# A change to a kernel

A Trainium2 kernel in raw Bass. Each change is traced through the code before it is run; then its result is given, and at the end why.

## The inputs

From the reference program:

~~~python
D_MODEL = 1024
BATCH = 1
SEQ = 128
DEPTH = 2
DEC_BATCH = 1
DEC_SEQ = 512
PAST_LEN = 128
GRID_W = 64
BLOCK = 128
ROPE_BASE = 10000.0
EPS = 1e-6
N_Q_HEADS = 8
N_KV_HEADS = 2
HEAD_DIM = 64
ATT_Q = N_Q_HEADS * HEAD_DIM
ATT_KV = N_KV_HEADS * HEAD_DIM
N_RET_HEADS = 4
RET_DK = 128
RET_DV = 128
RET_W = N_RET_HEADS * RET_DK
N_MLP_GROUPS = 4
MLP_W = 512
MLP_GC = MLP_W // N_MLP_GROUPS
N_BRANCH = 3
IN_COLS = ATT_Q + 2 * ATT_KV + 4 * RET_W + 2 * MLP_W + N_BRANCH * D_MODEL
N_MOD = 6
N_EXPERTS = 16
N_EXPERT_GROUPS = 4
EXPERTS_PER_GROUP = N_EXPERTS // N_EXPERT_GROUPS
TOP_K = 2
EXPERT_FF = 512
MOE_BLOCK = 128
kernel_name = 'hybrid_diffusion_prefix_trunk_step'
~~~

The reference program's inputs, by name, type and shape:

~~~text
x_prompt: float32 [1, 128, 1024]
x_sample: float32 [1, 512, 1024]
cache_k: float32 [1, 2, 128, 2, 64]
cache_v: float32 [1, 2, 128, 2, 64]
state_ret_fwd: float32 [1, 2, 4, 128, 128]
state_ret_bwd: float32 [1, 2, 4, 128, 128]
c: float32 [1, 1024]
c_ctx: float32 [1024]
w_mod: float32 [2, 1024, 6144]
b_mod: float32 [2, 6144]
norm1: float32 [2, 1024]
norm2: float32 [2, 1024]
w_in: float32 [2, 1024, 6912]
q_norm: float32 [2, 64]
k_norm: float32 [2, 64]
ret_decay_fwd: float32 [2, 4]
ret_decay_bwd: float32 [2, 4]
ret_gn: float32 [2, 512]
mlp_norm: float32 [2, 512]
w_spatial: float32 [2, 4, 128, 128]
b_spatial: float32 [2, 4, 128]
w_att_o: float32 [2, 512, 1024]
w_ret_o: float32 [2, 512, 1024]
w_mlp_o: float32 [2, 512, 1024]
w_out: float32 [2, 1024, 1024]
w_router: float32 [1024, 16]
b_router: float32 [16]
w_gate: float32 [2, 16, 1024, 512]
w_up: float32 [2, 16, 1024, 512]
w_down: float32 [2, 16, 512, 1024]
~~~

## The kernel

This version passes the check below. Parts that the changes do not touch are left out, as marked.

~~~python
from contextlib import ExitStack
import numpy as np
import concourse.bass as bass
from concourse import mybir
F32 = mybir.dt.float32
U32 = mybir.dt.uint32
F32R = mybir.dt.float32r
ALU = mybir.AluOpType
ACT = mybir.ActivationFunctionType
AX = mybir.AxisListType
P = 128
D = 1024
KD = D // P
LAYERS = 2
NT = 5
NS = 4
PROMPT = NT - 1
T = NT * P
GRID_W = 64
EPS = 1e-6
HQ, HKV, DH = 8, 2, 64
# ... lines 22 to 25 left out
NE, NG, EPG = 16, 4, 4
FF = 512
NBLK = 26
NTAB = NBLK + 2
OVER_PAIRS = (NBLK - NE) // 2
HALF = 2048
RAW, HIGH = 9, 4
HALVES = 6 * NE
# ... lines 34 to 41 left out
def rope_table(dim):
# ... lines 43 to 45 left out
    half = dim // 2
# ... lines 47 to 52 left out
def shape_tables():
    i = np.arange(P, dtype=np.float32)
    row = np.broadcast_to(i, (P, P))
    col = row.T
# ... lines 57 to 67 left out
class Signal:
    def __init__(self, sem, per, before=0):
        self.sem, self.per, self.before = sem, per, before
    def at(self, l, n):
        return l * self.per + (self.before + n)
class Steps:
    def __init__(self, eng, sem):
        self.eng, self.sem, self.n = eng, sem, 0
    def mark(self, ins):
        ins.then_inc(self.sem, 1)
        self.n += 1
    def settle(self):
        self.eng.wait_ge(self.sem, self.n)
    def do(self, ins):
        self.mark(ins)
        self.settle()
def trunk(nc, I, O):
    with ExitStack() as ctx:
        def sem(name):
            return ctx.enter_context(nc.semaphore(name))
        def signal(name, per, before=0):
            return Signal(sem(name), per, before)
# ... lines 90 to 97 left out
        work = sb("work", 17664)
        hT = sb("hT", KD * T)
        branch = sb("branch", 3 * 4 * T)
        const = sb("const", PERSISTENT.shape[1])
        small = sb("small", 3900)
# ... lines 103 to 117 left out
        ps = ctx.enter_context(nc.psum_tensor("ps", [P, 8, 512], F32))
        def w_(a, n):
            return work[:, a:a + n]
        e_raw = [ring_lo[:, n * HALF:(n + 1) * HALF] if n < 8 else w_((n - 8) * HALF, HALF) for n in range(RAW)]
        slot = [ring_lo[:, s * SLOT:(s + 1) * SLOT] for s in range(4)] + [w_(0, SLOT), w_(SLOT, SLOT)]
        at = [0]
        def take(tensor, n):
            at[0] += n
            return tensor[:, at[0] - n:at[0]]
        ident = take(const, P)
        before = take(const, P)
# ... lines 129 to 134 left out
        token_id = take(const, NT)
        full_blocks = take(const, NT - 1)
        iota_b = take(const, NTAB)
        iota_s = take(const, P)
        assert at[0] == PERSISTENT.shape[1]
        at[0] = 0
# ... lines 141 to 153 left out
        st = take(small, 60)
        st2 = take(small, 60)
        bn = take(small, HR * 6)
        bna = take(small, HR * 2)
        negmax = take(small, 40)
        psums = take(small, 40)
        recip = take(small, 40)
# ... lines 161 to 166 stand in the diff
        retT = branch[:, 4 * T:8 * T].rearrange("p (c t) -> p c t", c=4)
        cmT = branch[:, 8 * T:12 * T].rearrange("p (c t) -> p c t", c=4)
        aux = branch[:, 4 * T:8 * T]
# ... lines 170 to 176 left out
        xin = sem("xin")
# ... lines 178 to 197 left out
        uses, use_of, slot_of, plan, expert_base = [0] * 6, {}, {}, [], {}
# ... lines 199 to 224 left out
        ssq1 = signal("ssq1", NT)
        rt_a = signal("roots", 17)
        ms_v = signal("mean_squares", 17)
        xn_v = signal("xn_ready", NT)
# ... lines 229 to 305 left out
        NB2 = 2 * OVER_PAIRS
# ... lines 307 to 313 left out
        eh_p = signal("half_product", HALVES)
# ... lines 315 to 319 left out
        ey_a = signal("expert_y", NE)
# ... lines 321 to 325 left out
        a_p = signal("gate_up", 2 * NB2)
        si_a = signal("silu_gate", NB2)
        hd_v = signal("hidden", NB2)
        ht_p = signal("hidden_turned", NB2)
        ht_v = signal("hiddenT", NB2)
# ... lines 331 to 340 stand in the diff
            if e < NE:
                turns += [("gate", e, 0), ("gate", e, 1), ("up", e, 0)]
# ... lines 343 to 346 left out
        def half_at(l, n):
            return half_in[n % RAW].sem, half_in[n % RAW].at(l, 16 * (n // RAW + 1))
        def w(eng, sig, l, n):
            eng.wait_ge(sig.sem, sig.at(l, n))
        def w_loop(eng, sig, value):
            eng.wait_ge(sig.sem, value)
            eng.sem_inc(waited, 1)
        def full_at(key):
            return 16 * (use_of[key] + 1)
        def last_read(key):
# ... lines 357 to 367 left out
            return sig.sem, sig.at(l, n)
        block = ctx.enter_context(nc.Block())
        @block.sync
        def _(sp):
            def load(s, src, nk, cols):
                sp.dma_start(slot[s][:, 0:nk * cols].rearrange("p (k c) -> p k c", k=nk), src).then_inc(full[s], 16)
            def rows(ap):
                return ap.rearrange("(k p) c -> p k c", p=P)
            def source(key):
                if key[0] == "mod":
                    g, j = divmod(key[2], 4)
                    return rows(I["w_mod"][key[1], 2 * P * j:2 * P * (j + 1), 2048 * g:2048 * (g + 1)]), 2, 2048
                l, name = key
                if name in ("o1", "o2"):
                    return rows(I["w_ret_o" if name == "o1" else "w_mlp_o"][l]), 4, D
                if name[:3] == "out":
                    h = int(name[3])
                    return rows(I["w_out"][l, :, 512 * h:512 * h + 512]), KD, 512
                c0 = {"q": 0, "kv": 512, "qr": C_QR, "kr": C_QR + 512, "vr": C_QR + 1024, "gr": C_QR + 1536,
                      "mu": C_MU, "mv": C_MU + 512}.get(name)
                if c0 is None:
                    c0 = C_GATE + D * int(name[1]) + 512 * int(name[2])
                cols = 256 if name == "kv" else 512
                return rows(I["w_in"][l, :, c0:c0 + cols]), KD, cols
# ... lines 392 to 400 left out
            def load_half(l, n):
                kind, e, h = turns[n]
                src = I[f"w_{kind}"][l, e]
                nk = 2 if kind == "down" else 4
                src = src[nk * P * h:nk * P * (h + 1), :]
# ... lines 406 to 414 stand in the diff
                        sp.wait_ge(*last_read((key[1], guest[s])))
                    held[s] = key
                    if key[1] == "o0":
# ... lines 418 to 426 left out
                for n in range(HALVES):
                    if n < 8:
                        sp.wait_ge(*last_read(held[n // 2]))
                    elif n < RAW:
                        w(sp, h2_out, l, 16 * NT)
                        w(sp, h2_p, l, NT)
# ... lines 433 to 441 stand in the diff
                            load(s, src, nk, cols)
                    with sp.Fori(1, OVER_PAIRS) as j:
                        for half in range(2):
                            e = sp.value_load(slots_u[0:1, bass.ds(2 * j + (E_OVER + half), 1)],
                                              min_val=0, max_val=NE - 1)
# ... lines 447 to 455 stand in the diff
        sq1 = w_(5120, D)
        zr = w_(0, NT * 3 * 512).rearrange("p (t i c) -> p t i c", t=NT, i=3)
        qT = w_(7680, 4 * T).rearrange("p (i t) -> p i t", i=4)
        kT = w_(10240, 768)
        zq = w_(11264, NT * 768).rearrange("p (t c) -> p t c", t=NT)
        prob = [w_(15104 + 640 * a, 640) for a in range(2)]
# ... lines 462 to 484 left out
        sq2 = w_(13824, D)
        h2 = w_(0, NT * D).rearrange("p (t d) -> p t d", t=NT)
        shift2 = [w_(5120, D), branch[:, 5120:6144]]
        gain2 = [w_(6144, D), branch[:, 6144:7168]]
# ... lines 489 to 495 stand in the diff
                        (branch[:, 6528:7040], branch[:, 7040:7552]))
            c = 8 * T + 512 + 1024 * (g - 1)
            return branch[:, c:c + 512], branch[:, c + 512:c + 1024]
        xb = [w_(8192 + D * b, D) for b in range(2)]
        xbT = [w_(10240 + D * b, D) for b in range(2)]
        sa = [w_(12288 + 512 * b, 512) for b in range(2)]
        hd = [w_(13312 + 512 * b, 512) for b in range(2)]
        hdT = [w_(14336 + 512 * b, 512) for b in range(2)]
        yb = [w_(15360 + D * b, D) for b in range(2)]
        y1 = [w_(5120 + D * t, D) for t in range(NT)]
        y2 = [w_(12288 + D * t, D) for t in range(NT)]
        gate2 = w_(10240, 2 * D).rearrange("p (s d) -> p s d", s=2)
        exb = [w_(10240 + D * b, D) for b in range(2)]
        ehd = w_(16384, FF)
        eyb = [branch[:, D * b:D * (b + 1)] for b in range(2)]
        zeros = branch[:, 8 * T:8 * T + 512]
        cond_rows = hT[0:16, 0:P]
        at[0] = 8 * T
        (r_sc, r_sel, r_mask, r_oh0, r_oh1, r_oh, r_tmp, r_masked) = (
            take(branch, NT * NE).rearrange("p (t e) -> p t e", t=NT) for _ in range(8))
# ... lines 516 to 523 left out
        r_wn = [take(branch, NT) for _ in range(2)]
# ... lines 525 to 536 left out
        def bank(b, n=512):
            return ps[:, b, 0:n]
# ... lines 539 to 546 left out
        def cond_of(tt):
            return 1 if tt == PROMPT else 0
# ... lines 549 to 551 left out
        def _(pe):
            def mm(out, lhsT, rhs, k, n):
                return pe.matmul(out, lhsT, rhs, start=(k == 0), stop=(k == n - 1))
            def mod_group(l, g, b):
                pe.wait_ge(bias_in[g], 16 * (l + 1))
                for k in range(KD):
                    key = ("mod", l, 4 * g + k // 2)
                    if k % 2 == 0:
                        pe.wait_ge(full[slot_of[key]], full_at(key))
# ... lines 561 to 576 left out
            for l in range(LAYERS):
# ... lines 578 to 671 left out
                def values(v):
# ... lines 673 to 679 left out
                    for c in range(nk):
                        for a in range(2):
                            kv = 640 + DH * a
# ... lines 683 to 900 left out
                for tt in range(NT):
                    out = ps[:, 1, tt * NE:(tt + 1) * NE]
                    for t2 in range(tt):
                        mm(out, ones, r_oh[:, t2, :], t2, tt + 1)
                    mm(out, before, r_oh[:, tt, :], tt, tt + 1)
                for tt in range(NT):
                    i = mm(ps[:, 1, 80:96], ones, r_oh[:, tt, :], tt, NT)
                i.then_inc(rk_p2.sem, 1)
# ... lines 909 to 915 stand in the diff
                    on = 0 if j is None else 1
                    pe.wait_ge(xb_in[b].sem, xb_in[b].at(l, 16 * ((n - b) // 2 + 1)) + (16 * j if on else 0))
                    if n >= 1:
                        pe.wait_ge(xt_a.sem, xt_a.at(l, n) + (2 * j if on else 0))
# ... lines 920 to 941 left out
                def half_product(n):
# ... lines 943 to 974 left out
                    i.then_inc(eh_p.sem, 1)
# ... lines 976 to 984 left out
                def pair(j, n0, u0):
# ... lines 986 to 988 left out
                    def gate(b):
                        pe.wait_ge(xt_a.sem, xt_a.at(l, n0 + b + 1) + 2 * j)
                        pe.wait_ge(y_a.sem, y_a.at(l, 2 * (n0 + b) - 2) + 4 * j)
# ... lines 992 to 1000 left out
                    def turn_h(b):
                        pe.wait_ge(hd_v.sem, hd_v.at(l, n0 + b + 1) + 2 * j)
# ... lines 1003 to 1005 left out
                    def down(b):
                        pe.wait_ge(ht_v.sem, ht_v.at(l, n0 + b + 1) + 2 * j)
                        wt = got(3 * b + 2)
                        for half in range(2):
                            if half == 0:
                                pe.wait_ge(y_a.sem, y_a.at(l, 2 * (n0 + b) - 1) + 4 * j)
# ... lines 1012 to 1014 left out
                            i.then_inc(y_p.sem, 1)
# ... lines 1016 to 1031 left out
                with pe.Else():
# ... lines 1033 to 1035 left out
                    pe.sem_inc(y_p.sem, 2 * OVER)
        @block.scalar
        def _(act):
            A = act.activation
# ... lines 1040 to 1043 left out
            act.sem_inc(y_a.sem, y_a.before)
# ... lines 1045 to 1047 left out
            A(scT, ps[:, 7, 0:16], ACT.Silu).then_inc(cond_s, 1)
            step = Steps(act, a_step)
            roots = [0]
            def root(l, ap):
                roots[0] += 1
                act.wait_ge(ms_v.sem, roots[0])
                A(ap, ap, ACT.Sqrt).then_inc(rt_a.sem, 1)
            def take_mods(l, g, b):
                act.wait_ge(mod_mm, l * NGRP + g + 1)
                rows = mod_area(l, g)[1]
                for j in range(4):
                    A(rows[32 * j:32 * j + 2, :], ps[32 * j:32 * j + 2, b, :], ACT.Copy).then_inc(mod_ev, 1)
            def square_in(tt):
                A(sq1, xr[:, tt, :], ACT.Square, accum_out=st[:, tt:tt + 1]).then_inc(ssq1.sem, 1)
            act.wait_ge(xin, 32)
            for tt in range(NT):
                if tt >= 1:
                    act.wait_ge(ssq1.sem, tt)
# ... lines 1066 to 1068 left out
            for l in range(LAYERS):
# ... lines 1070 to 1076 left out
                def take_z(g):
# ... lines 1078 to 1087 left out
                    A(dst, bank(4 + g % 4, n), ACT.Copy, scale=(float(P) ** -0.5 if retention_k else 1.0)
                      ).then_inc(z_a.sem, 1)
                w(act, mc_v, l, 2)
                if l > 0:
# ... lines 1092 to 1097 stand in the diff
                    if tt + 2 < NT:
                        modulate(tt + 2)
                w(act, aux_in, l, aux_in.per)
                step.do(A(lg, lg, ACT.Exp))
                step.do(A(lg, lg, ACT.Copy, scale=-1.0))
# ... lines 1103 to 1108 left out
                A(dec_chunk, lg, ACT.Exp, scale=float(P)).then_inc(dec_a.sem, 1)
# ... lines 1110 to 1113 left out
                def take_qk(tt):
# ... lines 1115 to 1118 left out
                    A(kT[:, k0:k0 + P], bank(2 + tt % 2, P), ACT.Copy).then_inc(qt_a.sem, 1)
# ... lines 1120 to 1131 left out
                def take_probs(u):
# ... lines 1133 to 1136 left out
                    A(probT[u % 2][:, 0:n], two(4)[:, 0:n], ACT.Copy).then_inc(pt_a.sem, 1)
                def take_att(v):
# ... lines 1139 to 1141 left out
                    A(attT[:, v % 4, tok(v // 4)], bank(6 + v % 2, P), ACT.Copy).then_inc(at_a.sem, 1)
# ... lines 1143 to 1156 left out
                A(sf_st[0], s_raw[:, 0:512], ACT.Copy).then_inc(st_a.sem, 1)
                A(sb_st[NS - 1], s_raw[:, 512:1024], ACT.Copy).then_inc(st_a.sem, 1)
                def take_ret(tt):
                    w(act, rt_p, l, tt + 1)
                    A(retT[:, :, tok(tt)], heads(bank(7)), ACT.Copy).then_inc(rt_ev.sem, 1)
                def silu_ret(tt):
                    w(act, gr_p, l, tt + 1)
                    A(sgr[tt], bank(gr_bank(tt)), ACT.Silu).then_inc(gr_a.sem, 1)
                def take_rk(tt):
# ... lines 1166 to 1168 left out
                    A(flat(rkT), bank(3), ACT.Copy).then_inc(rk_a.sem, 1)
# ... lines 1170 to 1184 left out
                def gelu(g):
                    w(act, m_p, l, g + 1)
                    A((gv if g < NT else gu)[:, g % NT, :], bank(g % 4), ACT.Gelu_apprx_tanh).then_inc(m_a.sem, 1)
                def take_cm(tt):
                    w(act, cm_p, l, tt + 1)
                    A(cmT[:, :, tok(tt)], heads(bank(6 + tt % 2)), ACT.Copy).then_inc(cm_a.sem, 1)
# ... lines 1191 to 1199 left out
                for n in range(24):
# ... lines 1201 to 1203 left out
                    A(in_halves(sg[n % 2]), halves(2 * (n % 2)), ACT.Sigmoid).then_inc(g_a.sem, 1)
                def take_h2(tt):
                    w(act, h2_p, l, tt + 1)
                    A(h2T[:, 0:4, tok(tt)], heads(bank(4 + 2 * (tt % 2))), ACT.Copy).then_inc(h2_a.sem, 1)
                for tt in range(NT):
# ... lines 1209 to 1211 left out
                    A(sq2, xh[:, tt, :], ACT.Square, accum_out=st[:, tt:tt + 1]).then_inc(ssq2.sem, 1)
# ... lines 1213 to 1217 left out
                A(flat(r_sc), bank(3, NT * NE), ACT.Sigmoid).then_inc(sc_a.sem, 1)
                if l + 1 < LAYERS:
                    take_mods(l + 1, 0, 4)
                def pair(j, n0):
                    def take_x(b, n):
                        act.wait_ge(xt_p.sem, xt_p.at(l, n + 1) + 2 * j)
                        A(xbT[b], ps[:, 0:2, :].rearrange("p b c -> p (b c)"), ACT.Copy).then_inc(xt_a.sem, 1)
                    def gate(b):
                        act.wait_ge(a_p.sem, a_p.at(l, 2 * (n0 + b) + 1) + 4 * j)
                        A(sa[b], bank(2 + b), ACT.Silu).then_inc(si_a.sem, 1)
                    def store(b):
# ... lines 1229 to 1236 stand in the diff
                    take_x(1, n0 + 1)
                    gate(1)
                    store(0)
                    take_x(0, n0 + 2)
                    store(1)
                def cast(n):
# ... lines 1243 to 1247 left out
                    A(e_high[n % HIGH], e_raw[n % RAW], ACT.Copy).then_inc(ec_a.sem, 1)
                def rows_high(e):
                    w(act, ex_p, l, e + 1)
                    A(ex_high[e % 2], ps[:, 0:2, :].rearrange("p b c -> p (b c)"), ACT.Copy).then_inc(ex_a.sem, 1)
                def hidden_high(e):
                    w(act, eq_p, l, e + 1)
                    A(eh_high, bank(4), ACT.Copy).then_inc(eq_a.sem, 1)
# ... lines 1255 to 1260 left out
                for n, (kind, e, h) in enumerate(turns):
                    if kind == "gate" and h == 1:
# ... lines 1263 to 1265 left out
                        A(ehd, bank(2), ACT.Silu).then_inc(es_a.sem, 1)
# ... lines 1267 to 1270 left out
                    if kind == "down" and h == 1:
                        b = e % 2
# ... lines 1273 to 1279 stand in the diff
                        cast(n + HIGH)
                n_over = act.value_load(slots_u[0:1, N_OVER:N_OVER + 1], min_val=0, max_val=9)
                for b in range(2):
                    w(act, ey_out[b], l, 16 * NE // 2)
                with act.If(n_over > 0):
                    w(act, xt_p, l, 1)
                    A(xbT[0], ps[:, 0:2, :].rearrange("p b c -> p (b c)"), ACT.Copy).then_inc(xt_a.sem, 1)
                    with act.Fori(0, OVER_PAIRS) as j:
                        pair(j, 0)
                with act.Else():
                    act.sem_inc(xt_a.sem, OVER + 1)
                    act.sem_inc(si_a.sem, OVER)
                    act.sem_inc(y_a.sem, 2 * OVER)
                    for b in range(2):
# ... lines 1294 to 1312 stand in the diff
            TT, TS, STT = V.tensor_tensor, V.tensor_scalar, V.scalar_tensor_tensor
            step = Steps(V, v_step)
            roots = [0]
            def inverse_root(ap, out, inv_n):
                roots[0] += 1
                TS(out=ap, in0=ap, scalar1=inv_n, scalar2=EPS, op0=ALU.mult, op1=ALU.add).then_inc(ms_v.sem, 1)
                V.wait_ge(rt_a.sem, roots[0])
                step.do(V.reciprocal(out, ap))
            def norm_in(l, tt):
                w(V, ssq1, l, tt + 1)
# ... lines 1323 to 1332 stand in the diff
                              bank(6).rearrange("p (c j r) -> p r j c", c=4, j=4)[:, 0:2]).then_inc(mc_v.sem, 1)
                step.settle()
                w(V, au_p, l, 2)
                V.tensor_copy(wsT, bank(5)).then_inc(ws_v.sem, 1)
                w(V, mc_v, l, 1)
                gains = modc[:, 0:32].rearrange("p (s m k) -> p s m k", s=2, m=2)[:, :, 1, :]
# ... lines 1339 to 1344 stand in the diff
                    for k in range(4, KD):
                        i = TS(out=h3[:, k, tok(tt)], in0=ps[:, 2 * (tt % 2) + 1, (k - 4) * P:(k - 3) * P],
                               scalar1=modc[:, c0 + KD + k:c0 + KD + k + 1], scalar2=modc[:, c0 + k:c0 + k + 1],
                               op0=ALU.mult, op1=ALU.add)
# ... lines 1349 to 1366 left out
                    high = slot_r[high_slot[name]]
                    V.tensor_copy(high, slot[s_]).then_inc(zh_v.sem, 1)
# ... lines 1369 to 1374 stand in the diff
                    split_h(tt)
                for tt in range(NT):
                    w(V, z_a, l, 2 * tt + 2)
                    step.do(TT(out=qk_tmp, in0=zq[:, tt, 0:640], in1=zq[:, tt, 0:640], op=ALU.mult))
                    step.do(V.tensor_reduce(st[:, tt * 10:tt * 10 + 10], qk_tmp.rearrange("p (h d) -> p h d", d=DH),
# ... lines 1380 to 1420 left out
                TT(out=dec_in, in0=dec_tmp[:, 0], in1=dec_tmp[:, 1], op=ALU.add).then_inc(dec_v.sem, 1)
# ... lines 1422 to 1431 left out
                def norm_probs(u):
# ... lines 1433 to 1435 left out
                    TS(out=prob[u % 2][:, 0:n], in0=prob[u % 2][:, 0:n], scalar1=recip[:, u:u + 1], scalar2=None,
                       op0=ALU.mult).then_inc(nm_v.sem, 1)
# ... lines 1438 to 1446 left out
                for n, (back, tt) in enumerate(STATES):
# ... lines 1448 to 1455 left out
                    TT(out=new, in0=st_tmp, in1=bank(n % 2), op=ALU.add).then_inc(kv_v.sem, 1)
# ... lines 1457 to 1465 left out
                for tt in range(NT):
                    w(V, in_p, l, tt + 1)
                    TT(out=inner[tt % 2], in0=heads(bank(4)), in1=dec_in, op=ALU.mult).then_inc(in_v.sem, 1)
# ... lines 1469 to 1488 left out
                    TT(out=o_tmp, in0=o_tmp, in1=sgr[tt], op=ALU.mult).then_inc(rn_v.sem, 1)
                V.tensor_copy(h_hi, hT[:, :]).then_inc(hh_v.sem, 1)
                def split_gate(n):
                    br, c = divmod(n, KD)
                    name = f"g{br}{c // 4}"
                    V.wait_ge(full[slot_of[l, name]], full_at((l, name)))
# ... lines 1495 to 1506 left out
                for tt in range(NT):
                    STT(out=gv[:, tt, :], in0=gv[:, tt, :], scalar=st2[:, tt:tt + 1], in1=mlp_gain, op0=ALU.mult,
                        op1=ALU.mult).then_inc(vn_v.sem, 1)
# ... lines 1510 to 1520 left out
                for n in range(24):
# ... lines 1522 to 1525 left out
                    if n < KD:
                        TT(out=in_halves(mixT[:, c, :]), in0=in_halves(sg[n % 2]), in1=prod, op=ALU.mult).then_inc(mix_v.sem, 1)
                    else:
                        w(V, mix_v, l, n)
                        step.do(TT(out=in_halves(mix_tmp), in0=in_halves(sg[n % 2]), in1=prod, op=ALU.mult))
                        TT(out=mixT[:, c, :], in0=mixT[:, c, :], in1=mix_tmp, op=ALU.add).then_inc(mix_v.sem, 1)
# ... lines 1532 to 1536 left out
                def residual(tt):
                    for half in range(2):
# ... lines 1539 to 1544 left out
                        TT(out=xh[:, tt, cs], in0=xh[:, tt, cs], in1=out_tmp, op=ALU.add).then_inc(x_v.sem, 1)
                def norm_mid(tt):
                    cond = cond_of(tt)
# ... lines 1548 to 1551 left out
                    TT(out=h2[:, tt, :], in0=h2[:, tt, :], in1=shift2[cond], op=ALU.add).then_inc(h2_v.sem, 1)
# ... lines 1553 to 1604 left out
                TT(out=r_oh, in0=r_oh0, in1=r_oh1, op=ALU.add).then_inc(oh_v.sem, 1)
# ... lines 1606 to 1626 left out
                for n in range(2):
# ... lines 1628 to 1632 left out
                    for m in range(1, NT - 1):
                        step.do(STT(out=r_fl, in0=r_rank[n], scalar=full_blocks[:, m:m + 1], in1=r_fl, op0=ALU.is_ge,
                                    op1=ALU.add))
                    step.mark(STT(out=r_mod[n], in0=r_fl, scalar=-float(P), in1=r_rank[n], op0=ALU.mult, op1=ALU.add))
                    step.do(TT(out=r_ob, in0=r_ob, in1=r_ef[n], op=ALU.subtract))
                    step.do(TT(out=r_hi, in0=r_hi, in1=r_ob, op=ALU.mult))
# ... lines 1639 to 1647 stand in the diff
                for n in range(2):
                    step.do(V.tensor_copy(slots_u[:, DEST + NT * n:DEST + NT * n + NT], r_dest[n]))
                step.mark(V.tensor_copy(slots_u[:, N_OVER:N_OVER + 1], run[:, NE - 1:NE]))
                step.do(TT(out=r_le, in0=run.unsqueeze(1).broadcast_to([P, OVER, NE]),
                           in1=iota_b[:, 0:OVER].unsqueeze(2).broadcast_to([P, OVER, NE]), op=ALU.is_le))
                step.do(V.tensor_reduce(r_eo, r_le, AX.X, ALU.add))
# ... lines 1654 to 1660 stand in the diff
                    for b in range(2):
                        V.wait_ge(si_a.sem, si_a.at(l, n0 + b + 1) + 2 * j)
                        V.wait_ge(a_p.sem, a_p.at(l, 2 * (n0 + b) + 2) + 4 * j)
                        TT(out=hd[b], in0=sa[b], in1=bank(4 + b), op=ALU.mult).then_inc(hd_v.sem, 1)
                        V.wait_ge(ht_p.sem, ht_p.at(l, n0 + b + 1) + 2 * j)
# ... lines 1666 to 1680 left out
                for n, (kind, e, h) in enumerate(turns):
# ... lines 1682 to 1685 left out
                    if kind == "up" and h == 1:
                        w(V, es_a, l, e + 1)
                        w(V, eh_p, l, n + 1)
                        TT(out=ehd, in0=ehd, in1=bank(3), op=ALU.mult).then_inc(ed_v.sem, 1)
# ... lines 1690 to 1695 left out
                    with V.Fori(0, OVER_PAIRS) as j:
                        pair(j, 0)
# ... lines 1698 to 1715 stand in the diff
            G = pool
            def load_bias(l, g):
# ... lines 1718 to 1727 left out
            def spread(out, ap):
                return G.dma_start(out, ap.partition_broadcast(P))
# ... lines 1730 to 1733 left out
            def layer_inputs(l):
                for out, nm in ((qk_gain[:, 0:DH], "q_norm"), (qk_gain[:, DH:2 * DH], "k_norm"),
                                (ret_gain, "ret_gn"), (mlp_gain, "mlp_norm"), (lg[:, 0:4], "ret_decay_fwd"),
                                (lg[:, 4:8], "ret_decay_bwd")):
                    spread(out, I[nm][l]).then_inc(aux_in.sem, 16)
# ... lines 1739 to 1749 left out
            G.dma_start(xr[:, 0:NS, :], I["x_sample"].rearrange("o (t p) d -> p (o t) d", p=P)).then_inc(xin, 16)
            G.dma_start(xr[:, PROMPT, :], I["x_prompt"].rearrange("o p d -> (o p) d")).then_inc(xin, 16)
# ... lines 1752 to 1755 left out
            G.wait_ge(full[slot_of["mod", 0, 2]], full_at(("mod", 0, 2)))
            layer_inputs(0)
            for l in range(LAYERS):
                def mod_row_of(cond, m):
                    return mod_dram[l, cond, m, :]
                if l == 0:
                    G.wait_ge(xin, 32)
                else:
                    w(G, cb_v, l - 1, NT)
                G.dma_start(x_dram.rearrange("(t p) d -> p t d", p=P), xr).then_inc(xs_out.sem, 16)
# ... lines 1766 to 1775 left out
                for tt in range(NT):
                    w(G, z_p, l, 4 * NT + tt + 1)
                    for n in range(2):
                        high = h_high[n].rearrange("p (k t) -> p k t", k=4)[:, :, tok(tt)]
                        low = h_lo.rearrange("p (k t) -> p k t", k=KD)[:, 4 * n:4 * n + 4, tok(tt)]
                        G.tensor_tensor(out=h3[:, 4 * n:4 * n + 4, tok(tt)], in0=high.bitcast(F32),
                                        in1=low.bitcast(F32), op=ALU.add).then_inc(hr_g.sem, 1)
# ... lines 1783 to 1785 left out
                if l == 0:
                    G.memset(zeros, 0.0).then_inc(zeroed, 1)
                    G.wait_ge(zeroed, 2)
                    for half in range(2):
                        G.dma_start(y_dram[NE * P:NBLK * P, half * 512:half * 512 + 512].rearrange("(b p) d -> p b d", p=P),
                                    zeros.unsqueeze(1).broadcast_to([P, OVER, 512])).then_inc(y_zero, 16)
# ... lines 1792 to 1798 left out
                for n, (back, tt) in enumerate(STATES):
                    if n >= 2:
                        w(G, kv_p, l, n - 1)
                    G.tensor_tensor(out=heads(kdec[n % 2]), in0=heads(zr[:, tt, 1, :]),
                                    in1=dec_k[:, 4 * back:4 * back + 4].unsqueeze(2).broadcast_to([P, HR, P]),
                                    op=ALU.mult).then_inc(kd_g.sem, 1)
# ... lines 1805 to 1817 left out
                for cond in range(2):
                    spread(gate1[:, cond, :], mod_row_of(cond, 2)).then_inc(res_in.sem, 16)
                w(G, g_p, l, 24)
                spread(shift2[0], mod_row_of(0, 3)).then_inc(mod2_in.sem, 16)
                spread(gain2[0], mod_row_of(0, 4)).then_inc(mod2_in.sem, 16)
                spread(norm2_row, I["norm2"][l]).then_inc(mod2_in.sem, 16)
                G.dma_start(xh, x_dram.rearrange("(t p) d -> p t d", p=P)).then_inc(res_in.sem, 16)
                w(G, o3_p, l, 24)
                spread(shift2[1], mod_row_of(1, 3)).then_inc(mod2p_in.sem, 16)
                spread(gain2[1], mod_row_of(1, 4)).then_inc(mod2p_in.sem, 16)
# ... lines 1828 to 1835 left out
                if l + 1 < LAYERS:
                    first_inputs(l + 1)
                    layer_inputs(l + 1)
                w(G, de_v, l, 1)
                w(G, tk_v, l, 1)
                w(G, h2_out, l, 16 * NT)
                def gather(b, col):
                    G.tensor_copy(slots_u[:, BLK_IDX + b:BLK_IDX + b + 1], slots_u[:, col]).then_inc(idx_g.sem, 1)
                def fetch(b):
                    G.indirect_dma_start(xb[b], None, h2_dram,
                                         bass.IndirectOffsetOnAxis(ap=slots_u[:, BLK_IDX + b:BLK_IDX + b + 1], axis=0)
                                         ).then_inc(xb_in[b].sem, 16)
# ... lines 1848 to 1854 left out
                for e in range(1, NE):
                    fetch_rows(e)
                def pair(j, n0):
                    w_loop(G, xt_p, xt_p.at(l, n0 + 1) + 2 * j)
                    for b, n in ((1, n0 + 1), (0, n0 + 2)):
                        gather(b, bass.ds(2 * j + (NE + n), 1))
                        w_loop(G, idx_g, idx_g.at(l, n + 1) + 2 * j)
                        fetch(b)
                n_over = G.value_load(slots_u[0:1, N_OVER:N_OVER + 1], min_val=0, max_val=9)
                w(G, ex_p, l, NE)
                with G.If(n_over > 0):
                    w(G, eh_p, l, HALVES)
# ... lines 1867 to 1870 left out
                        pair(j, 0)
                    for b in range(2):
                        w(G, xb_in[b], l, xb_in[b].per)
                    w(G, y_p, l, 2 * NB2)
                    for cond in range(2):
                        spread(gate2[:, cond, :], mod_row_of(cond, 5)).then_inc(g2_in.sem, 16)
                with G.Else():
                    G.sem_inc(idx_g.sem, OVER + 1)
                    for b in range(2):
                        G.sem_inc(xb_in[b].sem, xb_in[b].per)
                    for cond in range(2):
                        spread(gate2[:, cond, :], mod_row_of(cond, 5)).then_inc(g2_in.sem, 16)
                w(G, eh_p, l, HALVES)
                w(G, y_p, l, 2 * NB2)
                for b in range(2):
                    w(G, y_out[b], l, y_out[b].per)
                    w(G, ey_out[b], l, ey_out[b].per)
# ... lines 1888 to 1893 left out
                if l + 1 == LAYERS:
                    for tt in range(NT):
                        w(G, cb_v, l, tt + 1)
                        out = O["y_sample"][0, tok(tt), :] if tt < NS else O["y_prompt"][0]
                        G.dma_start(out, xr[:, tt, :]).then_inc(fin_out, 16)
            G.wait_ge(kv_out.sem, LAYERS * kv_out.per)
            G.wait_ge(st_out.sem, LAYERS * st_out.per)
# ... lines 1901 to 1907 left out
def kernel(**inputs):
# ... lines 1909 to 1919 left out
    for key, a in arrays.items():
        ins[key[3:-5]] = nc.dram_tensor(key, a.shape, _mybir.dt.from_np(a.dtype), kind="ExternalInput").ap()
# ... lines 1922 to 1926 left out
~~~

## The check

Each version is built for the chip and then run in the instruction-level simulator with its race detector on. The run must end, and the outputs must be finite and agree with the reference within bounds. A version can fail by a data race, a semaphore race, a deadlock, NaN or inf, wrong values, a read of memory that it has not written, or a refusal by the build. The simulator fills memory that was never written with NaN and refuses most reads of bytes that still belong to an earlier tile. The race detector takes semaphore waits and drains, with what follows from them, as order. Queue order serves between TensorE's matmuls and transposes, except in the row-tile case below; on another engine it does not order a compute instruction's write after an earlier compute instruction's read, whatever the distance. It also counts as data races, when nothing orders them, two engines on one PSUM bank and 32-partition quadrant, reads included; two matmuls from different row tiles of one tiling mode into one bank and quadrant; and two Pool instructions in which different Q7 cores both read or both write the same 16 partitions, the cores being counted from each operand's start partition. A wait on an engine's compute instruction covers its earlier compute instructions. Most reads of SBUF or PSUM bytes last written under another tensor's name are refused, padding included.

## Change 1, to the kernel above

~~~diff
--- before.py
+++ after.py
@@ -161,6 +161,7 @@
         scT = take(small, 16)
         mean_var = take(small, 2 * HR)
         v_cache = take(small, P)
+        slot_w = take(small, NTAB)
         assert at[0] <= 3900, at[0]
         xr = w_(0, NT * D).rearrange("p (t d) -> p t d", t=NT)
         attT = branch[:, 0:4 * T].rearrange("p (c t) -> p c t", c=4)
@@ -331,10 +332,10 @@
         y_p = signal("down", 2 * NB2)
         y_a = signal("y_ready", 2 * NB2, 3)
         y_out = [signal(f"y_out{b}", 16 * NB2 // 2, 16) for b in range(2)]
-        w0_a = signal("y1_weighted", NT)
         g2_in = signal("gate2_in", 32)
         yy_in = [signal(f"y_rows{t}_in", 32) for t in range(NT)]
         cb_v = signal("combined", NT)
+        ir_v = signal("x_inverse_root", NT - 1)
         fin_out = sem("fin_out")
         turns = []
         for e in range(NE + 1):
@@ -406,9 +407,13 @@
                 sp.dma_start(e_raw[n % RAW], src.rearrange("(p k) c -> p (k c)", k=nk)
                              ).then_inc(half_in[n % RAW].sem, 16)
             held = [None] * 6
+            early = [(l + 1, name) for l in range(LAYERS - 1) for name in ("q", "kv", "qr")]
             for key in plan:
                 if key[0] != "experts":
                     s = slot_of[key]
+                    if key in early:
+                        held[s] = key
+                        continue
                     if held[s] is not None:
                         sp.wait_ge(*last_read(held[s]))
                     if key[0] == "mod" and key[2] // 4 == 1 and s in guest:
@@ -433,9 +438,9 @@
                     else:
                         w(sp, eh_p, l, n - RAW + 1)
                     load_half(l, n)
-                w(sp, eh_p, l, HALVES)
                 n_over = sp.value_load(slots_u[0:1, N_OVER:N_OVER + 1], min_val=0, max_val=9)
                 with sp.If(n_over > 0):
+                    w(sp, eh_p, l, HALVES)
                     for half in range(2):
                         e = sp.value_load(slots_u[0:1, E_OVER + half:E_OVER + half + 1], min_val=0, max_val=NE - 1)
                         for s, src, nk, cols in expert(l, e, half):
@@ -447,9 +452,18 @@
                             for s, src, nk, cols in expert(l, e, half):
                                 read_before(l, half, j, s)
                                 load(s, src, nk, cols)
+                    w(sp, y_p, l, 2 * NB2)
+                    for ahead in early:
+                        if ahead[0] == l + 1:
+                            load(slot_of[ahead], *source(ahead))
                 with sp.Else():
                     for s in range(6):
                         sp.sem_inc(full[s], 16 * OVER_PAIRS)
+                    for ahead in early:
+                        if ahead[0] == l + 1:
+                            s = slot_of[ahead]
+                            w(sp, eh_p, l, max(n for n in range(HALVES) if n % RAW // 2 == s) + 1)
+                            load(s, *source(ahead))
                 w(sp, y_p, l, 2 * NB2)
                 held = [None] * 6
         xn = w_(6144, NT * D).rearrange("p (t d) -> p t d", t=NT)
@@ -489,7 +503,7 @@
         norm2_row = w_(7168, D)
         h2T = branch[:, 0:KD * T].rearrange("p (k t) -> p k t", k=KD)
         slot_oh = [w_(8192 + NT * P * n, NT * P).rearrange("p (t s) -> p t s", t=NT) for n in range(2)]
-        block_oh = [w_(9472 + NT * NTAB * n, NT * NTAB).rearrange("p (t b) -> p t b", t=NT) for n in range(2)]
+        block_oh = [w_(9472 + 2 * NT * NTAB * n, 2 * NT * NTAB).rearrange("p (t b) -> p t b", t=NT) for n in range(2)]
         def mod_area(l, g):
             if g == 0:
                 return ((w_(11264, 512), w_(11776, 512)) if l == 0 else
@@ -909,7 +923,7 @@
                 for n in range(2):
                     w(pe, tab_v, l, n + 1)
                     for tt in range(NT):
-                        i = mm(ps[:, 2, 0:NTAB], slot_oh[n][:, tt, :], block_oh[n][:, tt, :], n * NT + tt, 2 * NT)
+                        i = mm(ps[:, 2, 0:2 * NTAB], slot_oh[n][:, tt, :], block_oh[n][:, tt, :], n * NT + tt, 2 * NT)
                 i.then_inc(tk_p.sem, 1)
                 w(pe, tk_v, l, 1)
                 def turn_x(b, n, j=None):
@@ -1092,6 +1106,10 @@
                     w(act, cb_v, l - 1, NT)
                 modulate(0)
                 modulate(1)
+                if l > 0:
+                    w(act, ssq1, l, NT - 1)
+                    square_in(NT - 1)
+                    root(l, st[:, NT - 1:NT])
                 for tt in range(NT):
                     take_z(2 * tt)
                     take_z(2 * tt + 1)
@@ -1229,8 +1247,8 @@
                         act.wait_ge(y_out[b].sem, y_out[b].at(l, 16 * (n0 // 2)) + 16 * j)
                         for half in range(2):
                             act.wait_ge(y_p.sem, y_p.at(l, 2 * (n0 + b) + half + 1) + 4 * j)
-                            A(yb[b][:, half * 512:half * 512 + 512], bank(2 + b if half else 7),
-                              ACT.Copy).then_inc(y_a.sem, 1)
+                            A(yb[b][:, half * 512:half * 512 + 512], bank(2 + b if half else 7), ACT.Copy,
+                              scale=slot_w[:, bass.ds(2 * j + (NE + n0 + b), 1)]).then_inc(y_a.sem, 1)
                         act.wait_ge(y_a.sem, y_a.at(l, 2 * (n0 + b) + 2) + 4 * j)
                         act.dma_start(y_dram[bass.ds((2 * j + (NE + b)) * P, P), :], yb[b]).then_inc(y_out[b].sem, 16)
                     gate(0)
@@ -1273,7 +1291,8 @@
                         w(act, eh_p, l, n + 1)
                         if e >= 2:
                             w(act, ey_out[b], l, 16 * (e // 2))
-                        A(eyb[b], ps[:, 5:7, :].rearrange("p b c -> p (b c)"), ACT.Copy).then_inc(ey_a.sem, 1)
+                        A(eyb[b], ps[:, 5:7, :].rearrange("p b c -> p (b c)"), ACT.Copy, scale=slot_w[:, e:e + 1]
+                          ).then_inc(ey_a.sem, 1)
                         w(act, ey_a, l, e + 1)
                         act.dma_start(y_dram[e * P:(e + 1) * P, :], eyb[b]).then_inc(ey_out[b].sem, 16)
                     if n + HIGH < HALVES:
@@ -1294,19 +1313,15 @@
                         act.sem_inc(y_out[b].sem, 16 * OVER_PAIRS)
                 for b in range(2):
                     w(act, y_out[b], l, 16 * NB2 // 2)
-                def weigh(tt):
-                    w(act, yy_in[tt], l, 32)
-                    A(y1[tt], y1[tt], ACT.Copy, scale=r_wn[0][:, tt:tt + 1]).then_inc(w0_a.sem, 1)
-                weigh(0)
-                for tt in range(NT):
-                    if tt + 1 < NT:
-                        weigh(tt + 1)
-                    if l + 1 < LAYERS:
+                if l + 1 < LAYERS:
+                    for tt in range(NT - 1):
                         w(act, cb_v, l, tt + 1)
                         if tt >= 1:
                             w(act, ssq1, l + 1, tt)
                         square_in(tt)
                         root(l + 1, st[:, tt:tt + 1])
+                        w(act, ir_v, l, tt + 1)
+                        A(xn[:, tt, :], xr[:, tt, :], ACT.Copy, scale=st2[:, tt:tt + 1]).then_inc(xn_v.sem, 1)
         @block.vector
         def _(dve):
             V = dve
@@ -1323,10 +1338,7 @@
                 inverse_root(st[:, tt:tt + 1], st2[:, tt:tt + 1], 1.0 / D)
                 TS(out=xn[:, tt, :], in0=xr[:, tt, :], scalar1=st2[:, tt:tt + 1], scalar2=None,
                    op0=ALU.mult).then_inc(xn_v.sem, 1)
-            V.wait_ge(xin, 32)
-            for tt in range(NT):
-                norm_in(0, tt)
-            for l in range(LAYERS):
+            def mod_cols(l):
                 w(V, au_p, l, 1)
                 step.mark(V.tensor_copy(modc[:, 32:40], bank(4, KD)))
                 V.tensor_copy(modc[:, 0:32].rearrange("p (s j c) -> p s j c", s=2, j=4),
@@ -1339,6 +1351,12 @@
                 STT(out=gains, in0=gains, scalar=1.0, in1=modc[:, 32:40].unsqueeze(1).broadcast_to([P, 2, KD]),
                     op0=ALU.add, op1=ALU.mult).then_inc(mc_v.sem, 1)
                 w(V, mc_v, l, 2)
+            V.wait_ge(xin, 32)
+            for tt in range(NT):
+                norm_in(0, tt)
+            for l in range(LAYERS):
+                if l == 0:
+                    mod_cols(0)
                 def modulate(tt):
                     w(V, tr_p, l, tt + 1)
                     c0 = 16 * cond_of(tt)
@@ -1369,6 +1387,8 @@
                 modulate(0)
                 modulate(1)
                 split_z("qr")
+                if l > 0:
+                    norm_in(l, NT - 1)
                 for tt in range(NT):
                     if tt + 2 < NT:
                         modulate(tt + 2)
@@ -1639,9 +1659,12 @@
                     step.do(TT(out=r_hi, in0=r_hi, in1=r_ef[n], op=ALU.add))
                     step.mark(STT(out=r_dest[n], in0=r_hi, scalar=float(P), in1=r_rank[n], op0=ALU.mult, op1=ALU.add))
                     step.do(TT(out=r_fl, in0=r_hi, in1=r_fl, op=ALU.add))
-                    step.do(TT(out=block_oh[n], in0=iota_b.unsqueeze(1).broadcast_to([P, NT, NTAB]),
+                    ids, weights = block_oh[n][:, :, 0:NTAB], block_oh[n][:, :, NTAB:2 * NTAB]
+                    step.do(TT(out=weights, in0=iota_b.unsqueeze(1).broadcast_to([P, NT, NTAB]),
                                in1=r_fl.unsqueeze(2).broadcast_to([P, NT, NTAB]), op=ALU.is_equal))
-                    step.do(TT(out=block_oh[n], in0=block_oh[n], in1=token_id.unsqueeze(2).broadcast_to([P, NT, NTAB]),
+                    step.do(TT(out=ids, in0=weights, in1=token_id.unsqueeze(2).broadcast_to([P, NT, NTAB]),
+                               op=ALU.mult))
+                    step.do(TT(out=weights, in0=weights, in1=r_wn[n].unsqueeze(2).broadcast_to([P, NT, NTAB]),
                                op=ALU.mult))
                     TT(out=slot_oh[n], in0=iota_s.unsqueeze(1).broadcast_to([P, NT, P]),
                        in1=r_mod[n].unsqueeze(2).broadcast_to([P, NT, P]), op=ALU.is_equal).then_inc(tab_v.sem, 1)
@@ -1654,7 +1677,9 @@
                 step.do(TS(out=r_eo, in0=r_eo, scalar1=float(NE - 1), scalar2=None, op0=ALU.min))
                 V.tensor_copy(slots_u[:, E_OVER:E_OVER + OVER], r_eo).then_inc(de_v.sem, 1)
                 w(V, tk_p, l, 1)
+                step.mark(V.tensor_copy(slot_w, ps[:, 2, NTAB:2 * NTAB]))
                 V.tensor_copy(slots_u[:, 0:NTAB], ps[:, 2, 0:NTAB]).then_inc(tk_v.sem, 1)
+                step.settle()
                 w(V, de_v, l, 1)
                 w(V, tk_v, l, 1)
                 def pair(j, n0):
@@ -1698,18 +1723,25 @@
                 with V.Else():
                     V.sem_inc(hd_v.sem, OVER)
                     V.sem_inc(ht_v.sem, OVER)
+                if l + 1 < LAYERS:
+                    mod_cols(l + 1)
                 w(V, g2_in, l, 32)
                 w(V, y_p, l, 2 * NB2)
                 for tt in range(NT):
-                    w(V, w0_a, l, tt + 1)
-                    step.do(STT(out=y1[tt], in0=y2[tt], scalar=r_wn[1][:, tt:tt + 1], in1=y1[tt], op0=ALU.mult,
-                                op1=ALU.add))
+                    last = tt - 1 if l + 1 < LAYERS and tt >= 1 else None
+                    w(V, yy_in[tt], l, 32)
+                    step.do(TT(out=y1[tt], in0=y1[tt], in1=y2[tt], op=ALU.add))
+                    if last is not None:
+                        w(V, ssq1, l + 1, last + 1)
+                        roots[0] += 1
+                        TS(out=st[:, last:tt], in0=st[:, last:tt], scalar1=1.0 / D, scalar2=EPS, op0=ALU.mult,
+                           op1=ALU.add).then_inc(ms_v.sem, 1)
                     step.do(TT(out=y1[tt], in0=y1[tt], in1=gate2[:, cond_of(tt), :], op=ALU.mult))
+                    if last is not None:
+                        V.wait_ge(rt_a.sem, roots[0])
+                        V.reciprocal(st2[:, last:tt], st[:, last:tt]).then_inc(ir_v.sem, 1)
                     TT(out=xr[:, tt, :], in0=xh[:, tt, :], in1=y1[tt], op=ALU.add).then_inc(cb_v.sem, 1)
-                    if l + 1 < LAYERS and tt >= 1:
-                        norm_in(l + 1, tt - 1)
                 if l + 1 < LAYERS:
-                    norm_in(l + 1, NT - 1)
                     w(V, cb_v, l, NT)
         @block.gpsimd
         def _(pool):
~~~

### Trace

1. The diff, in order.
 - `slot_w`, 28 columns, is taken from `small`.
 - `w0_a` goes and `ir_v` comes, 4 per layer.
 - SP skips q, kv and qr of layer 1 in the plan and loads them after layer 0's experts. The common `eh_p` wait moves into the If.
 - `block_oh` doubles to 280 columns per n.
 - The table product writes 56 columns of bank 2.
 - ACT does tile 4's square and root at the start of layer 1.
 - The two expert output copies take a scale from `slot_w`.
 - ACT's `weigh` goes. ACT now writes `xn[:, tt, :]` for tiles 0..3.
 - DVE's column work becomes `mod_cols` and is called before the combine. `norm_in(l, 4)` moves into the next layer.
 - The table build adds weights, `slot_w` is evacuated from bank 2, and the combine is an add with the root steps woven in.

2. Space. `slot_oh` occupies 8192..9472 of `work`. `block_oh` is 9472..9752 and 9752..10032, inside the tensor and clear of `xbT` at 10240. It lies under `xb[1]` (9216..10240), which is fetched only after `tk_v`, hence after the product that reads the table. The `small` total depends on lines left out, with 28 columns added against `assert at[0] <= 3900`; the printed lines cannot settle it. Bank 2 gets 56 fp32 columns, far below 512.

3. Table values. `weights` is the one-hot block match; `ids = weights * token_id`, then `weights = weights * r_wn[n]`, each under `step.do`, so the read of `weights` for `ids` precedes its overwrite. All ten matmuls write columns 0..55 in one group, so `start` clears the bits once. A slot without a token gets weight 0. The values are sound.

4. Does ACT see `slot_w`? DVE marks the `slot_w` copy and then issues `slots_u[:, 0:NTAB]` with `.then_inc(tk_v.sem, 1)`. A wait on the later instruction covers the earlier. PE and Pool wait on `tk_v`, and ACT stores `eyb` only after `w(act, eh_p, l, n + 1)`, which PE reaches after its `w(pe, tk_v, l, 1)`. That chain orders the read. `scale=slot_w[:, e:e + 1]` is a [128,1] pointer operand on ScalarE, a form the Trainium skill gives for ACTIVATE. In the pair the column is `2*j + 16 + b`, at most 27 if OVER_PAIRS = 5 has j up to 4 (8+16+1 = 25), within 28.

5. SP's early loads. HALVES = 96 and RAW = 9. The last half for s=0 is 91, for s=1 is 93, for s=2 is 95, for s=3 is 88. The Else branch waits `eh_p` for 92, 94, 96 or 89 before each load, which is the same release that `load_half` uses. If slot 2 is among the three, the 96 wait also covers a later load into slot 3. The slot assignment is in lines left out, so a missing wait there is possible but not shown. The If branch waits for `y_p` in full.

6. `mod_cols(l + 1)` ahead of the combine. It waits for `au_p` of layer 1. If PE waited for the combine before that product, this would be a cycle; PE's layer head is left out, so that is not guessed at. `modc` and `wsT` were last used in layer 0's earlier phases.

7. The combine's semaphores, layer 0. DVE tile 0: add, gate multiply, `xr[0]`, cb_v = 1. ACT tt=0 waits cb_v 1, squares, giving ssq1 1 of layer 1, then its root waits `ms_v`. DVE tile 1: waits `yy_in[1]`, adds, waits ssq1 1, issues the TS that raises `ms_v`, multiplies by the gate, waits `rt_a`, issues the reciprocal with ir_v = 1, then computes `xr[1]`, cb_v = 2. ACT tt=1 needs cb_v 2. A middle trip, tile 3, has last = 2 and the same shape; tile 4 has last = 3 and ends ir_v at 4, matching `NT - 1`. There is no cycle between the two engines.

8. Where does ACT's new `xn` write land? `xn = w_(6144, NT * D)`, so `xn[:, 0, :]` is `work` 6144..7168. `y1 = [w_(5120 + D * t, D)]`, so `y1[1]` is 6144..7168 too. In general `xn[tt]` is exactly `y1[tt+1]`, through xn[3] = y1[4] = 9216..10240.

9. Which event permits that write? ACT holds `w(act, ir_v, l, tt + 1)`. For tt=0 this is ir_v = 1, raised by the reciprocal in DVE's tile-1 trip. After that reciprocal DVE issues `TT(out=xr[:, tt, :], in0=xh[:, tt, :], in1=y1[tt], op=ALU.add)` with tt=1, which reads `y1[1]`, 6144..7168. The increment precedes this read on the queue, so it says nothing about the read's completion.

10. Could another wait close it? ACT's waits in the tt=0 trip are cb_v 1, the root's `ms_v`, and ir_v 1. The cb_v 2 increment belongs to the reading instruction itself, and ACT waits for it only in trip 1, after the `xn[0]` copy was issued. So ACT's write of `xn[0]` and DVE's read of `y1[1]` have no order in either direction. The same holds for xn[1] with y1[2], xn[2] with y1[3] and xn[3] with y1[4]. In the old code the DVE wrote `xn` in `norm_in`, called after the `xr` add, and its root handshake made it wait past that add.

11. Remaining places. The square scratch `sq1` is 5120..6144, which is `y1[0]`, and ACT writes it only after cb_v 1, whose instruction was the last reader. `xn[4]` is 10240..11264, over `gate2`, and is written in layer 1 after DVE waited for cb_v in full. ACT's tile-4 square waits for cb_v NT and ssq1 NT-1; its root pairs with DVE's `norm_in(l, NT - 1)` in the same count order. These close.

12. Weighing. The `xn[tt]` over `y1[tt+1]` overlap is unordered on every schedule, since it follows from printed addresses and waits alone. The hidden slot map, PE's layer head and the `small` sum are only possibilities. The forecast is a data race between ScalarE's write of `xn[:, 0, :]` and VectorE's read of `y1[1]` at the end of layer 0; finite wrong values would be the consequence without the detector.

Verdict before the run: it fails with a data race (chance of passing: 4 in 100).

### Result

The version failed with a data race.

~~~text
RaceCondition: Single-core race (core 0)
WRITE(work) without proper synchronization with prior op READ(work) which is DVE instruction #806, but this WRITE is only synchronized with DVE instructions through #805.
Prior Instruction I-15463 : DVE TensorTensor out=[dt.float32@work_set+1024:[[17664, 128], [1, 1024]]] in=[dt.float32@hT_set+1024:[[5120, 128], [1, 1024]], dt.float32@work_set+6144:[[17664, 128], [1, 1024]]] op=AluOpType.add  update:S[combined]++1
Current Instruction I-12634 : ACT Activation wait:S[x_inverse_root]>=1 out=[dt.float32@work_set+6144:[[17664, 128], [1, 1024]]] in=[dt.float32@work_set:[[17664, 128], [1, 1024]], 0, dt.float32@small_set+3472:[[3900, 128], [1, 1]], 0] func=ActivationFunctionType.Copy  update:S[xn_ready]++1
~~~

## Trying a fix

Steps 8 to 10 found this fault: the ACT write at `work` 6144 is `xn[:, 0, :]`, released by `x_inverse_root` at 1, DVE #805. The unordered reader, DVE #806, is the add over `y1[1]`. ACT must also wait for that add's `cb_v`, in all four trips.

~~~diff
--- before.py
+++ after.py
@@ -1322,4 +1322,5 @@
                         root(l + 1, st[:, tt:tt + 1])
                         w(act, ir_v, l, tt + 1)
+                        w(act, cb_v, l, tt + 2)
                         A(xn[:, tt, :], xr[:, tt, :], ACT.Copy, scale=st2[:, tt:tt + 1]).then_inc(xn_v.sem, 1)
         @block.vector
~~~

The count tt + 2 belongs to the add that reads `y1[tt + 1]`, so each `xn` write follows its reader; the last count is 5, equal to NT. ACT issues the root before this wait, and that DVE trip needs nothing later from ACT, so no cycle arises. The main risk is a hidden second fault in layer 1, above all SP's early loads, whose slot order and left-out lines cannot be checked. Chance of passing: 77 in 100.

The patched version passed the check.

The run confirms that the wait for `cb_v` at tt + 2 orders the four `xn` writes, with no deadlock and no second fault behind it; the patched version was not run on a chip. This cures the fault. It gives up the overlap of the copy with the next tile's `xr` add, and the `ir_v` wait beside it is now redundant. Moving `y1` up by D columns, with `gate2` moved clear, is another place.

## Why change 1 failed

The deciding rule is the stated check: a wait on an engine's compute instruction covers that instruction and the engine's earlier compute instructions, not a later one.

Before the change, VectorE wrote `xn` in `norm_in`, after the add and behind the root handshake and `step.do`.

A chip is exposed too (not run). The Trainium skill says that the engines run independently and that unsynchronised access to one memory is a real hazard, so the add may read normalised rows of tile 0.

The trace in hindsight. The forecast was right. Steps 8 to 10 decided it, and their addresses and counts recompute.

Step 4's "at most 27" holds as a bound but is loose: OVER_PAIRS is (26 - 16) / 2 = 5, so j ends at 4 and the largest column is 8 + 16 + 1 = 25, as its own bracket says.

Steps 2, 5 and 6 left doubts on left-out lines: the `small` sum, the slot map and PE's layer head. The failing version built, so the `small` assert held. Its run reached the combine, which VectorE issues after `mod_cols(l + 1)`, so that wait did not deadlock. The message says nothing about the early loads; the patched version leaves them as they were and passed, so the check found no fault in them on the path that it ran.

To carry over. When a write moves from the engine that last read a reused buffer to another engine, list the tiles that share its bytes, including those off by one index. Then check that the awaited increment comes from the last reader, from a later compute instruction or drain of the reader's engine, or from any instruction that is itself ordered after the read.
